# Gated SiLU: SiLU of the first half times the second half

A Trainium2 kernel in Tile, and a series of changes to it. Each change is traced through the code, then its result is given.

The kernel flattens `x` to 16384 rows of 2048 values and walks them in 16 tiles of 1024 rows, 8 rows on each of 128 partitions. Loads go out on the scalar queue into `xt`, ScalarE writes the SiLU of the first half into `ot` in four chunks of two rows, VectorE multiplies each chunk in place by the second half, and stores leave on the sync queue. Each pool has two slots, 64 KiB per partition for an `xt` and 32 KiB for an `ot`, 192 KiB in all; two loads are issued before the loop, and `load(i + 2)` follows the work of tile `i`. Tile derives the semaphores from the accesses, `tc.manual_schedule()` keeps the written order, and a finalize hook moves the first load ahead of the first barrier.

## The reference

~~~python
import numpy as np
def setup_inputs():
    batch, seq, dim = (32, 512, 2048)
    return {'x': np.random.randn(batch, seq, dim).astype(np.float32)}
def reference(x: np.ndarray) -> np.ndarray:
    half_dim = x.shape[-1] // 2
    x1, x2 = (x[..., :half_dim].copy(), x[..., half_dim:].copy())
    silu_x1 = x1 * (1 / (1 + np.exp(-x1)))
    return (silu_x1 * x2).astype(np.float32)
import numpy as _np_drawn
_drawn = setup_inputs
def setup_inputs():
    _np_drawn.random.seed(145520721)
    return _drawn()
~~~

## The kernel

This version passes the check below.

~~~python
from contextlib import ExitStack
import concourse.bass as bass
import concourse.tile as tile
from concourse import bass_utils, mybir
from concourse._compat import with_exitstack
def issue_ahead_of_the_first_barrier(nc):
    head, body = nc.main_func.blocks[:2]
    load = next(ins for ins in body.instructions if type(ins).__name__ == "InstDMACopy")
    at = next(
        j for j, ins in enumerate(head.instructions)
        if ins.engine == load.engine and type(ins).__name__ == "InstDrain"
    )
    body.instructions = [ins for ins in body.instructions if ins.name != load.name]
    head.instructions = head.instructions[:at] + [load] + head.instructions[at:]
@with_exitstack
def kernel_body(
    ctx: ExitStack,
    tc: tile.TileContext,
    x: bass.AP,
    out: bass.AP,
):
    nc = tc.nc
    P = nc.NUM_PARTITIONS
    x_flat = x.flatten_outer_dims()
    out_flat = out.flatten_outer_dims()
    num_rows, in_cols = x_flat.shape
    half = in_cols // 2
    dt = x_flat.dtype
    K = 8
    KC = 2
    PLAN = [K] * (num_rows // (P * K))
    in_pool = ctx.enter_context(tc.tile_pool(name="in_pool", bufs=2))
    out_pool = ctx.enter_context(tc.tile_pool(name="out_pool", bufs=2))
    plan = []
    row = 0
    for k in PLAN:
        plan.append((row, k))
        row += P * k
    assert row == num_rows
    n_tiles = len(plan)
    def view(flat, i):
        row0, k = plan[i]
        return flat[row0:row0 + P * k].rearrange("(p k) d -> p k d", k=k)
    nc.at_finalize(issue_ahead_of_the_first_barrier)
    ctx.enter_context(tc.manual_schedule())
    loaded = {}
    def load(i):
        xt = in_pool.tile([P, K, in_cols], dt, name="xt")
        nc.scalar.dma_start(out=xt[:, :plan[i][1], :], in_=view(x_flat, i))
        loaded[i] = xt
    load(0)
    load(1)
    for i in range(n_tiles):
        k = plan[i][1]
        xt = loaded.pop(i)
        last = i == n_tiles - 1
        ov = view(out_flat, i)
        ot = out_pool.tile([P, K, half], dt, name="ot")
        for c in range(0, k, KC):
            ce = min(c + KC, k)
            nc.scalar.activation(
                out=ot[:, c:ce, :],
                in_=xt[:, c:ce, :half],
                func=mybir.ActivationFunctionType.Silu,
            )
            nc.vector.tensor_mul(
                out=ot[:, c:ce, :],
                in0=ot[:, c:ce, :],
                in1=xt[:, c:ce, half:],
            )
            if last:
                nc.sync.dma_start(out=ov[:, c:ce, :], in_=ot[:, c:ce, :])
        if not last:
            nc.sync.dma_start(out=ov, in_=ot[:, :k, :])
        if i + 2 < n_tiles:
            load(i + 2)
_INS = ['x']
_OUTS = [((32, 512, 1024), 'float32')]
def kernel(**inputs):
    import numpy as _np
    import concourse.bacc as _bacc
    import concourse.tile as _tile
    from concourse import mybir as _mybir
    from concourse.bass_utils import run_bass_kernel_spmd as _run
    nc = _bacc.Bacc("TRN2", target_bir_lowering=False, num_devices=1)
    arrays, args = {}, []
    for name in _INS:
        a = _np.ascontiguousarray(inputs[name])
        if a.dtype.kind in "iu":
            a = a.astype(_np.int64)
        arrays[f"in_{name}_dram"] = a
        args.append(nc.dram_tensor(f"in_{name}_dram", a.shape, _mybir.dt.from_np(a.dtype), kind="ExternalInput").ap())
    for i, (shape, dtype) in enumerate(_OUTS):
        dt = _mybir.dt.from_np(_np.dtype(dtype))
        args.append(nc.dram_tensor(f"out_{i}_dram", shape, dt, kind="ExternalOutput").ap())
    with _tile.TileContext(nc) as tc:
        kernel_body(tc, *args)
    r = _run(nc, [arrays], core_ids=[0])
    got = tuple(r.results[0][f"out_{i}_dram"] for i in range(len(_OUTS)))
    return got[0]
~~~

## The check

Each version is built for the chip and then run in the instruction-level simulator with its race detector on. The run must end, and the outputs must be finite and agree with the reference within bounds. A version can fail by a data race (a PSUM bank conflict among them), a semaphore race, a deadlock, NaN or inf, wrong values, a read of memory that it has not written, or a refusal by the build. The simulator fills memory that was never written with NaN and refuses most reads of bytes that still belong to an earlier tile. Tile gives a tile its slot at its first write; tiles of one tag take their slots in the order in which the code first writes them, while other ready work may be reordered; a deadlock over slots is found when the kernel is built.

## Change 1, to the kernel above

~~~diff
--- before.py
+++ after.py
@@ -29,8 +29,8 @@
     K = 8
     KC = 2
     PLAN = [K] * (num_rows // (P * K))
-    in_pool = ctx.enter_context(tc.tile_pool(name="in_pool", bufs=2))
-    out_pool = ctx.enter_context(tc.tile_pool(name="out_pool", bufs=2))
+    xs = [nc.alloc_sbuf_tensor(f"xs{j}", [P, K, in_cols], dt).ap() for j in range(2)]
+    os = [nc.alloc_sbuf_tensor(f"os{j}", [P, K, half], dt).ap() for j in range(2)]
     plan = []
     row = 0
     for k in PLAN:
@@ -41,21 +41,34 @@
     def view(flat, i):
         row0, k = plan[i]
         return flat[row0:row0 + P * k].rearrange("(p k) d -> p k d", k=k)
-    nc.at_finalize(issue_ahead_of_the_first_barrier)
     ctx.enter_context(tc.manual_schedule())
     loaded = {}
     def load(i):
-        xt = in_pool.tile([P, K, in_cols], dt, name="xt")
+        xt = xs[i % 2]
         nc.scalar.dma_start(out=xt[:, :plan[i][1], :], in_=view(x_flat, i))
         loaded[i] = xt
-    load(0)
+    landed = tc.alloc_semaphore("first_landed")
+    hook = nc.pop_inst_callback()
+    body = nc.cur_bb.bb
+    nc.scalar.dma_start(out=xs[0][:, :plan[0][1], :], in_=view(x_flat, 0)).then_inc(landed, 16)
+    first = body.instructions[-1]
+    body.instructions = body.instructions[:-1]
+    nc.push_inst_callback(hook)
+    head = nc.main_func.blocks[0]
+    at = next(
+        j for j, ins in enumerate(head.instructions)
+        if ins.engine == first.engine and type(ins).__name__ == "InstDrain"
+    )
+    head.instructions = head.instructions[:at] + [first] + head.instructions[at:]
+    loaded[0] = xs[0]
     load(1)
+    nc.scalar.wait_ge(landed, 16)
     for i in range(n_tiles):
         k = plan[i][1]
         xt = loaded.pop(i)
         last = i == n_tiles - 1
         ov = view(out_flat, i)
-        ot = out_pool.tile([P, K, half], dt, name="ot")
+        ot = os[i % 2]
         for c in range(0, k, KC):
             ce = min(c + KC, k)
             nc.scalar.activation(
~~~

The change replaces the pools with fixed buffers `xs` and `os`, and places the first load by hand in the head block, outside Tile's tracking, with a `wait_ge` on `landed` before the loop. Two things are to be checked: whether every read of `xs[0]` on either engine comes after `landed` reaches 16, and whether each later rewrite of `xs` and `os` waits for the accesses before it.

The first writer of `xs[0]` is the load with `.then_inc(landed, 16)`. It is issued between `nc.pop_inst_callback()` and `nc.push_inst_callback(hook)`, cut away by `body.instructions[:-1]` and put into the head block, so Tile never traces it. `nc.scalar.wait_ge(landed, 16)` comes after the callback is back and is traced. Tile settles its schedule when the `TileContext` exits, over traced instructions only. Among those, the increments of `landed` add up to 0, and the wait asks for 16.

Scalar issues `load(1)` and stops at the wait. Behind it in the manual order stand the four activations of the first tile and `load(2)`. Each `tensor_mul` needs the `ot` chunk of its activation, and the first store needs the four multiplies. Vector and sync thus wait for scalar, and scalar waits for a count that no traced instruction raises.

The later rewrites of `xs` and `os` are traced behind their earlier accesses and are never reached. In the program order the head load would supply the 16 on a chip; the build's schedule cannot see it.

Verdict: it deadlocks.

Result: the version deadlocked.

~~~text
DeadlockException: Deadlock detected!
  line 109, in kernel: with _tile.TileContext(nc) as tc:
~~~

## Change 2, to the kernel above

~~~diff
--- before.py
+++ after.py
@@ -3,15 +3,6 @@
 import concourse.tile as tile
 from concourse import bass_utils, mybir
 from concourse._compat import with_exitstack
-def issue_ahead_of_the_first_barrier(nc):
-    head, body = nc.main_func.blocks[:2]
-    load = next(ins for ins in body.instructions if type(ins).__name__ == "InstDMACopy")
-    at = next(
-        j for j, ins in enumerate(head.instructions)
-        if ins.engine == load.engine and type(ins).__name__ == "InstDrain"
-    )
-    body.instructions = [ins for ins in body.instructions if ins.name != load.name]
-    head.instructions = head.instructions[:at] + [load] + head.instructions[at:]
 @with_exitstack
 def kernel_body(
     ctx: ExitStack,
@@ -29,8 +20,8 @@
     K = 8
     KC = 2
     PLAN = [K] * (num_rows // (P * K))
-    in_pool = ctx.enter_context(tc.tile_pool(name="in_pool", bufs=2))
-    out_pool = ctx.enter_context(tc.tile_pool(name="out_pool", bufs=2))
+    xs = [nc.alloc_sbuf_tensor(f"xs{j}", [P, K, in_cols], dt).ap() for j in range(2)]
+    os = [nc.alloc_sbuf_tensor(f"os{j}", [P, K, half], dt).ap() for j in range(2)]
     plan = []
     row = 0
     for k in PLAN:
@@ -41,11 +32,10 @@
     def view(flat, i):
         row0, k = plan[i]
         return flat[row0:row0 + P * k].rearrange("(p k) d -> p k d", k=k)
-    nc.at_finalize(issue_ahead_of_the_first_barrier)
     ctx.enter_context(tc.manual_schedule())
     loaded = {}
     def load(i):
-        xt = in_pool.tile([P, K, in_cols], dt, name="xt")
+        xt = xs[i % 2]
         nc.scalar.dma_start(out=xt[:, :plan[i][1], :], in_=view(x_flat, i))
         loaded[i] = xt
     load(0)
@@ -55,7 +45,7 @@
         xt = loaded.pop(i)
         last = i == n_tiles - 1
         ov = view(out_flat, i)
-        ot = out_pool.tile([P, K, half], dt, name="ot")
+        ot = os[i % 2]
         for c in range(0, k, KC):
             ce = min(c + KC, k)
             nc.scalar.activation(
~~~

The change replaces the two tile pools with fixed SBUF tensors `xs` and `os`, indexed by `i % 2`, and leaves the first load in the body. Two things are to be checked: whether Tile orders each new load into `xs[i % 2]` after the last reads of it without a pool, and whether each activation into `os[i % 2]` waits for the store issued two iterations earlier.

`load(i + 2)` is the last statement of iteration `i`, and it writes the same `xs[i % 2]` that the iteration read. By then the four activations and four `tensor_mul` calls that read this buffer have been traced. Tile derives the order from the accesses of traced instructions, and every access of `xs` and `os` is traced, so the new load gets write-after-read waits on those eight instructions and a write-after-write order behind the previous load. Readers of tile `i + 2` then wait for that load's completion. Both buffers have their first load issued before the loop, by `load(0)` and `load(1)`.

`os[i % 2]` is read by the sync store of iteration `i` and next written by the activations of iteration `i + 2`. The store was traced first, so each of those activations comes after its completion. Inside an iteration, a multiply follows its activation through the shared chunk of `ot`, and each store follows the multiplies of the chunks that it reads.

Every wait points backwards in the manual order, so no circle can form. The four buffers take 2 × 64 + 2 × 32 = 192 KiB per partition, below the 208 KiB that the Trainium skill's SBUF page gives as usable.

Verdict: it passes the check.

Result: the version passed the check.

## Change 3, on top of change 2

~~~diff
--- before.py
+++ after.py
@@ -19,35 +19,25 @@
     dt = x_flat.dtype
     K = 8
     KC = 2
-    PLAN = [K] * (num_rows // (P * K))
-    xs = [nc.alloc_sbuf_tensor(f"xs{j}", [P, K, in_cols], dt).ap() for j in range(2)]
-    os = [nc.alloc_sbuf_tensor(f"os{j}", [P, K, half], dt).ap() for j in range(2)]
-    plan = []
-    row = 0
-    for k in PLAN:
-        plan.append((row, k))
-        row += P * k
-    assert row == num_rows
-    n_tiles = len(plan)
-    def view(flat, i):
-        row0, k = plan[i]
-        return flat[row0:row0 + P * k].rearrange("(p k) d -> p k d", k=k)
-    ctx.enter_context(tc.manual_schedule())
+    n_tiles = num_rows // (P * K)
+    assert n_tiles * P * K == num_rows
+    in_pool = ctx.enter_context(tc.tile_pool(name="in_pool", bufs=2))
+    out_pool = ctx.enter_context(tc.tile_pool(name="out_pool", bufs=2))
+    xv = x_flat.rearrange("(n p k) d -> n p k d", p=P, k=K)
+    ov = out_flat.rearrange("(n p k) d -> n p k d", p=P, k=K)
     loaded = {}
     def load(i):
-        xt = xs[i % 2]
-        nc.scalar.dma_start(out=xt[:, :plan[i][1], :], in_=view(x_flat, i))
+        xt = in_pool.tile([P, K, in_cols], dt, name="xt")
+        nc.sync.dma_start(out=xt, in_=xv[i])
         loaded[i] = xt
     load(0)
     load(1)
     for i in range(n_tiles):
-        k = plan[i][1]
         xt = loaded.pop(i)
         last = i == n_tiles - 1
-        ov = view(out_flat, i)
-        ot = os[i % 2]
-        for c in range(0, k, KC):
-            ce = min(c + KC, k)
+        ot = out_pool.tile([P, K, half], dt, name="ot")
+        for c in range(0, K, KC):
+            ce = c + KC
             nc.scalar.activation(
                 out=ot[:, c:ce, :],
                 in_=xt[:, c:ce, :half],
@@ -59,9 +49,9 @@
                 in1=xt[:, c:ce, half:],
             )
             if last:
-                nc.sync.dma_start(out=ov[:, c:ce, :], in_=ot[:, c:ce, :])
+                nc.scalar.dma_start(out=ov[i][:, c:ce, :], in_=ot[:, c:ce, :])
         if not last:
-            nc.sync.dma_start(out=ov, in_=ot[:, :k, :])
+            nc.scalar.dma_start(out=ov[i], in_=ot)
         if i + 2 < n_tiles:
             load(i + 2)
 _INS = ['x']
~~~

The change returns to the two pools, drops the manual schedule, and moves loads to the sync queue and stores to the scalar queue. Two things are to be checked: whether the first writes of `xt` and `ot` find their two slots released under Tile's own ordering, and whether `xv[i]` and `ov[i]` name the same rows for every tile, including the last tile's chunked stores.

`load(0)` and `load(1)` take the two `xt` slots. `load(i + 2)` is written after the four activations and four multiplies of tile `i`, and the slot is released when those eight readers are done. The first write of `ot` in iteration `i` is its activation at `c = 0`; it needs the slot of iteration `i - 2`, which is released by that iteration's store. That store needs only the multiplies of iteration `i - 2`, all earlier in the code. Without the manual schedule ready work may move, but first writes of one tag keep their order and each release depends only on earlier instructions, so no circle arises. Sync now carries only loads, so a load waiting for its slot holds up no store.

Both views use `"(n p k) d -> n p k d"` with `p=P, k=K`, so index `[i]`, partition `p`, entry `k` is row `1024*i + 8*p + k` on either side. With 16384 rows there are 16 tiles, as the assert requires. In the last tile `c` takes 0, 2, 4 and 6 with `ce = c + KC`, so the four stores cover all 8 rows of each partition once.

Verdict: it passes the check.

Result: the version passed the check.
